# A change to a kernel

A Trainium2 kernel in raw Bass. Each change is traced through the code before it is run; then its result is given, and at the end why.

## The inputs

From the reference program:

~~~python
D_MODEL = 1024
BATCH = 1
SEQ = 256
DEPTH = 1
ATT_HEADS = 8
ATT_HEAD_DIM = 64
ATT_WIDTH = ATT_HEADS * ATT_HEAD_DIM
MOBA_BLOCK = 256
MOBA_TOPK = 3
MOBA_QBLOCK = 16
ROPE_THETA = 10000.0
HGRN_HEADS = 4
HGRN_KEY_DIM = 128
HGRN_VAL_DIM = 128
HGRN_FDIM = HGRN_HEADS * HGRN_KEY_DIM
HGRN_VDIM = HGRN_HEADS * HGRN_VAL_DIM
HGRN_CHUNK = 64
N_EXPERTS = 32
TOP_K = 4
D_EXPERT = 1024
SWIGLU_LIMIT = 7.0
SWIGLU_ALPHA = 1.702
MOE_BLOCK = 128
RMS_EPS = 1e-6
NEG = -1e30
IN_WIDTHS = [ATT_WIDTH, ATT_WIDTH, ATT_WIDTH,
             HGRN_FDIM, HGRN_FDIM, HGRN_VDIM, HGRN_VDIM,
             D_MODEL, D_MODEL]
D_IN = sum(IN_WIDTHS)
IN_SPLITS = list(np.cumsum(IN_WIDTHS)[:-1].tolist())
kernel_name = 'hybrid_moba_hgrn2_moe_block'
_drawn_inputs = setup_inputs
def setup_inputs(seed: int = 0) -> dict:
    key = jax.random.key(seed)
    ks = jax.random.split(key, 16)
    f32 = jnp.float32
    nrm = lambda k, shape, s: jax.random.normal(k, shape, f32) * s
    return {
        'x': jax.random.normal(ks[0], (BATCH, SEQ, D_MODEL), f32),
        'norm1_w': 1.0 + nrm(ks[1], (DEPTH, D_MODEL), 0.02),
        'w_in': nrm(ks[2], (DEPTH, D_MODEL, D_IN), D_MODEL ** -0.5),
        'moba_up': nrm(ks[3], (DEPTH, ATT_WIDTH, D_MODEL), ATT_WIDTH ** -0.5),
        'hgrn_lb_logits': nrm(ks[4], (DEPTH + 1, HGRN_FDIM), 0.1),
        'hgrn_norm_w': 1.0 + nrm(ks[5], (DEPTH, HGRN_VDIM), 0.02),
        'hgrn_up': nrm(ks[6], (DEPTH, HGRN_VDIM, D_MODEL), HGRN_VDIM ** -0.5),
        'w_out': nrm(ks[7], (DEPTH, D_MODEL, D_MODEL), D_MODEL ** -0.5),
        'norm2_w': 1.0 + nrm(ks[8], (DEPTH, D_MODEL), 0.02),
        'router_w': nrm(ks[9], (DEPTH, D_MODEL, N_EXPERTS), D_MODEL ** -0.5),
        'router_b': nrm(ks[10], (DEPTH, N_EXPERTS), 0.01),
        'w_gate_up': nrm(ks[11], (DEPTH, N_EXPERTS, D_MODEL, 2 * D_EXPERT), D_MODEL ** -0.5),
        'b_gate_up': nrm(ks[12], (DEPTH, N_EXPERTS, 2 * D_EXPERT), 0.01),
        'w_down': nrm(ks[13], (DEPTH, N_EXPERTS, D_EXPERT, D_MODEL), D_EXPERT ** -0.5),
        'b_down': nrm(ks[14], (DEPTH, N_EXPERTS, D_MODEL), 0.01),
        'final_norm_w': 1.0 + nrm(ks[15], (D_MODEL,), 0.02),
    }
def setup_inputs(seed=0):
    import zlib
    import numpy as np
    out = dict(_drawn_inputs(seed))
    spreads = {}
    factors = {'hgrn_lb_logits': 3.13,
     'hgrn_norm_w': 2.697,
     'b_gate_up': 8.0,
     'b_down': 8.0,
     'final_norm_w': 2.867}
    for name, (base, spread) in spreads.items():
        noise = np.random.default_rng([zlib.crc32(name.encode()), seed]).standard_normal(out[name].shape)
        drawn = base * np.exp(spread * noise) if base else spread * noise
        out[name] = __import__('jax').numpy.asarray(drawn.astype(out[name].dtype))
    for name, factor in factors.items():
        out[name] = (out[name] * factor).astype(out[name].dtype)
    return out
~~~

## The kernel

This version passes the check below. Parts that the changes do not touch are left out, as marked.

~~~python
import concourse.bass as bass
from concourse import mybir
from contextlib import ExitStack
F32 = mybir.dt.float32
F32R = mybir.dt.float32r
I32 = mybir.dt.int32
ALU = mybir.AluOpType
ACT = mybir.ActivationFunctionType
AX = mybir.AxisListType
P = 128
T = 256
TT = T // P
D = 1024
KD = D // P
HEADS, DH = 8, 64
GH, GK = 4, 128
CHUNK = 64
E = 32
TOPK = 4
CAP = 64
# ... lines 21 to 25 left out
BANKS = 8
# ... lines 27 to 31 left out
QA, KA, VA, QB, FB, IB, GB, GA0, GA1, GB0, GB1 = range(11)
LEVELS = [6, 5, 4, 3, 2, 1, 0]
NMASK = 7
DIAG = 6
# ... lines 36 to 46 stand in the diff
def lo_done(what, j):
    n = AT_PIECE[what, j]
# ... lines 49 to 67 stand in the diff
    return u
UNITS = bank_units()
AT_UNIT = {name: n for n, (name, _) in enumerate(UNITS)}
# ... lines 71 to 73 left out
    return who, sum(1 for _, w in UNITS[:n + 1] if w == who)
class Steps:
    def __init__(self, eng, own):
        self.eng, self.own, self.count, self.last = eng, own, {}, None
    def did(self, ins, sem=None, by=1):
        sem = self.own if sem is None else sem
        key = sem.name
        self.count[key] = self.count.get(key, 0) + by
        ins.then_inc(sem, by)
        self.last = (sem, self.count[key])
    def settle(self):
        self.eng.wait_ge(*self.last)
def hybrid_block(nc, A, out):
    ctx = ExitStack()
    with ctx:
        def sb(name, shape, dt=F32):
            return ctx.enter_context(nc.sbuf_tensor(name, shape, dt))
        def sem(name):
            return ctx.enter_context(nc.semaphore(name))
# ... lines 93 to 115 left out
        XN = sb("XN", [P, TT, D])
        M = sb("M", [P, 13 * 1024])
        S = sb("S", [P, 8, 4096])
        X = sb("X", [P, TT, D])
        CST = sb("CST", [P, 1152])
        MSK = sb("MSK", [P, NMASK, CHUNK], I32)
        ROWS = sb("ROWS", [32, P])
        COLS = sb("COLS", [P, 32])
        SMALL = sb("SMALL", [P, 640])
        ident, ucum = CST[:, 0:128], CST[:, 128:256]
# ... lines 126 to 134 left out
        def page(n, c=1):
            return SF[:, 1024 * n:1024 * (n + c)]
        qraw, kraw, rt1, rt2 = page(0), page(1), page(2), page(3)
        qs, kf, bcum, sgq = page(4), page(5), page(6), page(7)
        PT = page(4, 3).rearrange("p (h c) -> p h c", h=HEADS)
# ... lines 140 to 147 stand in the diff
            return M[:, 1024 * n:1024 * (n + c)]
        QKT = mpage(0, 2).rearrange("p (a j t) -> p a j t", a=2, j=4)
        qT, kT = QKT[:, 0], QKT[:, 1]
        VI = mpage(2, 2).rearrange("p (a t n) -> p a t n", a=2, t=TT)
        va, ib = VI[:, 0], VI[:, 1]
# ... lines 153 to 159 stand in the diff
        RB = mpage(6)[:, 256:256 + E]
        lgT = mpage(6)[0:E, 512:512 + T]
# ... lines 162 to 176 left out
        def h3(ap):
            return ap.rearrange("p (h t) -> p h t", h=GH)
        n1w = COLS[:, 0:8]
        lbrow0, lbrow1, hnw = COLS[:, 8:12], COLS[:, 12:16], COLS[:, 16:20]
        n2w = SMALL[:, 616:624]
        ss, rstd, eps = SMALL[:, 0:2], SMALL[:, 2:4], SMALL[:, 4:5]
        rroot = SMALL[:, 5:7]
# ... lines 184 to 205 left out
        def raw_part(what, j, lo=False):
# ... lines 207 to 213 left out
        def bank(name):
            return PS[AT_UNIT[name] % BANKS]
# ... lines 216 to 221 left out
        drained_by = {"act": sem("drained_by_act"), "dve": sem("drained_by_dve")}
        act_step, dve_step, pool_step = sem("act_step"), sem("dve_step"), sem("pool_step")
        pool_ready = sem("pool_ready")
        eps_ready, root_ready, xn_ready = sem("eps_ready"), sem("root_ready"), sem("xn_ready")
        f_ready, logf_ready, sgq_ready = sem("f_ready"), sem("logf_ready"), sem("sgq_ready")
        dec_in_ready, dec_ready = sem("dec_in_ready"), sem("dec_ready")
        lb_in_ready, lb_ready = sem("lb_in_ready"), sem("lb_ready")
        diff_ready, decay_ready, kq_ready, kx_ready, qk_ready = (
            sem(n) for n in ("diff_ready", "decay_ready", "kq_ready", "kx_ready", "qk_ready"))
        q_roped, k_roped = sem("q_roped"), sem("k_roped")
        dx_ready, dx_exp, mix_step = sem("dx_ready"), sem("dx_exp"), sem("mix_step")
        round_moved, fin_step = sem("round_moved"), sem("fin_step")
        smax_ready, exp_ready, prob_ready = sem("smax_ready"), sem("exp_ready"), sem("prob_ready")
        osq_ready, rms_ready, sig_ready, yb_ready, mix_ready = (
            sem(n) for n in ("osq_ready", "rms_ready", "sig_ready", "yb_ready", "mix_ready"))
# ... lines 237 to 242 left out
        ident_loaded = sem("ident_loaded")
        hi_ready, lo_ready = sem("hi_ready"), {"dve": sem("lo_ready_dve"), "pool": sem("lo_ready_pool")}
# ... lines 245 to 250 stand in the diff
        weights_used = sem("weights_used")
        selw_ready = sem("selw_ready")
# ... lines 253 to 259 left out
        def filled(eng, name):
            eng.wait_ge(bank_filled, AT_UNIT[name] + 1)
        def wait_drained(eng, name):
            who, n = drained(name)
            eng.wait_ge(drained_by[who], n)
# ... lines 265 to 283 left out
        def form_lo(eng, tensor_tensor, what, j):
            n = AT_PIECE[what, j]
            eng.wait_ge(hi_ready, n + 1)
            tensor_tensor(raw_part(what, j, lo=True), raw_part(what, j), hi_part(PIECES[n][3]),
                          ALU.subtract).then_inc(lo_ready[PIECES[n][2]], 1)
        block = ctx.enter_context(nc.Block())
        @block.sync
        def _(sp):
# ... lines 292 to 369 left out
            for n, (tt, half) in enumerate(((0, 0), (0, 1), (1, 0))):
                c = slice(512 * half, 512 * half + 512)
                sp.wait_ge(out_ready, n + 1)
                sp.dma_start(out[0, tt * P:(tt + 1) * P, c], XN[:, tt, c]).then_inc(out_stored, 16)
            sp.wait_ge(out_stored, 16 * 2 * TT)
        @block.gpsimd
        def _(pool):
            st = Steps(pool, pool_step)
            st.did(nc.gpsimd.memset(reset, 1.0))
            st.settle()
# ... lines 380 to 389 stand in the diff
                    t1 = rt1[:, 512 * tt:512 * tt + 512].rearrange("p (h f c) -> p h f c", h=HEADS, f=2)
                    t2 = rt2[:, 512 * tt:512 * tt + 512].rearrange("p (h f c) -> p h f c", h=HEADS, f=2)
# ... lines 392 to 394 left out
                    for f in range(2):
                        nc.gpsimd.tensor_tensor(t1[:, :, f, :], r4[:, :, f, :], cs, ALU.mult)
                        ins = nc.gpsimd.tensor_tensor(t2[:, :, f, :], r4[:, :, 1 - f, :], sn, ALU.mult)
                    st.did(ins)
# ... lines 399 to 406 stand in the diff
            for r0, n, name in ((0, 8, "norm1_w"), (8, 8, "hgrn_lb_logits"), (16, 4, "hgrn_norm_w")):
                se.dma_start(ROWS[r0:r0 + n, :], A[name].rearrange("a (r c) -> (a r) c", c=P)).then_inc(small_loaded, 16)
            with nc.allow_non_contiguous_dma(reason="8-byte pieces, once"):
                se.dma_start(n2w.rearrange("p (s k) -> p s k", k=2),
                             A["norm2_w"].rearrange("l (s p k) -> p (l s) k", p=P, k=2)).then_inc(n2w_loaded, 16)
            def root(dst, src, scale):
                return nc.scalar.activation(dst, src, ACT.Sqrt, bias=eps, scale=scale)
# ... lines 414 to 422 left out
            def copy_out(name, dst, src=None):
                filled(se, name)
                st.did(nc.scalar.copy(dst, bank(name)[:] if src is None else src), drained_by["act"])
            def round_hi(what, j):
                n = AT_PIECE[what, j]
                if PIECES[n][4]:
                    filled(se, PIECES[n][4])
# ... lines 430 to 491 stand in the diff
                name, dst, j = gates[n]
# ... lines 493 to 543 stand in the diff
            for j in range(4):
                if j == 3:
# ... lines 546 to 552 left out
            for n in range(2):
                for tt in range(TT):
# ... lines 555 to 558 left out
                    if n == 0:
                        st.did(nc.scalar.activation(ssb[:, tt:tt + 1], ssp[:, tt, 0:1], ACT.Identity, bias=eps,
                                                    scale=1.0 / D))
# ... lines 562 to 609 left out
            for tt in range(TT):
                se.wait_ge(moe_done, tt + 1)
                for n in range(2):
# ... lines 613 to 617 left out
                    if n == 0:
                        done += 1
                        nc.scalar.activation(ssb[:, tt:tt + 1], ssp[:, tt, 0:1], ACT.Identity, bias=eps,
                                             scale=1.0 / D).then_inc(act_step, 1)
                se.wait_ge(act_step, done)
                nc.scalar.activation(rroot[:, tt:tt + 1], ssp[:, tt, 1:2], ACT.Sqrt, bias=ssb[:, tt:tt + 1],
                                     scale=1.0 / D).then_inc(root3_ready, 1)
            se.wait_ge(rstd_ready, 2)
            nc.scalar.activation(XN[:, 1, 512:1024], XN[:, 1, 512:1024], ACT.Copy, scale=rstd[:, 1:2]).then_inc(act_step, 1)
            se.wait_ge(act_step, done + 1)
            se.dma_start(out[0, P:2 * P, 512:1024], XN[:, 1, 512:1024]).then_inc(out_stored, 16)
        @block.vector
        def _(ve):
            st = Steps(ve, dve_step)
            v = nc.vector
# ... lines 633 to 662 stand in the diff
            st.did(v.tensor_tensor(hT_lo, HT1, hT_hi, ALU.subtract), hT_lo_ready)
            ve.wait_ge(lb_ready, 1)
# ... lines 665 to 668 left out
            st.did(v.tensor_scalar(oml, lb, -1.0, 1.0, ALU.mult, ALU.add))
# ... lines 670 to 675 stand in the diff
                st.did(v.tensor_scalar(bcum[:, c], kf[:, c], oml[:, h:h + 1], lb[:, h:h + 1], ALU.mult, ALU.add), f_ready if h == GH - 1 else None)
# ... lines 677 to 690 stand in the diff
            st.settle()
            def differences(n):
                lv = LEVELS[n]
                h = 1 << lv
                if n >= 2:
                    ve.wait_ge(kq_ready, n - 1)
# ... lines 697 to 705 stand in the diff
                    b3 = bcum.rearrange("p (b t) -> p b t", t=2 * h)
                    st.did(v.tensor_tensor(d3, b3, b3[:, :, h - 1:h].to_broadcast([P, n_b, 2 * h]), ALU.subtract),
                           diff_ready)
            def factors(n):
                lv = LEVELS[n]
                h = 1 << lv
                ve.wait_ge(decay_ready, n + 1)
                if n >= 2:
                    filled(ve, f"L{LEVELS[n - 2]}")
                kq4, d4, k4, q4 = (a.rearrange("p (b f t) -> p b f t", f=2, t=h)
# ... lines 716 to 729 stand in the diff
                ve.wait_ge(dec_ready, 1)
# ... lines 731 to 778 stand in the diff
                st.did(v.reduce_max(mx[:, 1:2], s[:, 128:384], AX.X))
                st.settle()
# ... lines 781 to 809 stand in the diff
                st.did(v.scalar_tensor_tensor(out=oT[:, c], in0=oT[:, c], scalar=hnw[:, h:h + 1], in1=rms[:, c],
                                              op0=ALU.mult, op1=ALU.mult))
            ve.wait_ge(sig_ready, 1)
# ... lines 813 to 818 stand in the diff
                c = slice(512 * j, 512 * j + 512)
                filled(ve, f"mu{j}")
                drain(f"mu{j}", v.tensor_tensor(flat[:, c], bank(f"mu{j}")[:], gaT[:, c], ALU.mult))
                if j == 0:
                    ve.wait_ge(o_hi_ready, 1)
# ... lines 824 to 826 left out
            for j in range(4):
                c = slice(512 * j, 512 * j + 512)
                ve.wait_ge(sig_ready, 3)
                filled(ve, f"hu{j}")
                drain(f"hu{j}", v.tensor_tensor(gbT[:, c], bank(f"hu{j}")[:], gbT[:, c], ALU.mult))
# ... lines 832 to 1013 left out
        def _(pe):
            mm, tr = nc.tensor.matmul, nc.tensor.transpose
            n_unit = [0]
            def begin(name):
                assert UNITS[n_unit[0]][0] == name, (name, UNITS[n_unit[0]])
                if n_unit[0] >= BANKS:
                    wait_drained(pe, UNITS[n_unit[0] - BANKS][0])
                return bank(name)
            def end(ins):
                ins.then_inc(bank_filled, 1)
                n_unit[0] += 1
# ... lines 1025 to 1053 left out
            end(tr(begin("rows")[:, 0:20], ROWS[0:20, :], ident[0:20, 0:20]))
            for tt in range(TT):
# ... lines 1056 to 1061 stand in the diff
                who, n = lo_done(what, j)
                pe.wait_ge(lo_ready[who], n)
            def split_T(name, what, j, hi=hT_hi, lo=hT_lo, lo_there=(hT_lo_ready, 1), kn=KD):
                ps = begin(name)
                n = AT_PIECE[what, j]
                w_h, w_l = hi_part(PIECES[n][3]), raw_part(what, j, lo=True)
                pe.wait_ge(hi_ready, n + 1)
                for a in range(2):
                    for w, x in ((w_h, hi), (w_l, hi), (w_h, lo)):
                        if a == 0 and w is w_l:
                            wait_lo(what, j)
                        if a == 0 and x is lo:
                            pe.wait_ge(*lo_there)
                        for k in range(kn):
                            ins = mm(ps[:, T * a:T * a + T], w[:, k, P * a:P * a + P], x[:, k, :],
                                     start=(k == 0 and w is w_h and x is hi), stop=(k == kn - 1 and x is lo))
                end(ins)
            def split(name, what, tt, hi=hT_hi, lo=hT_lo, lo_there=(hT_lo_ready, 1)):
# ... lines 1080 to 1083 left out
                rows = slice(P * tt, P * tt + P)
# ... lines 1085 to 1087 left out
                wait_lo(what, 1)
# ... lines 1089 to 1093 left out
                             stop=(k == KD - 1))
                end(ins)
# ... lines 1096 to 1105 stand in the diff
                    lhs, rhs = h3(kf), h3(qs)
                elif name == "X":
                    pe.wait_ge(kx_ready, 1)
                    lhs = rhs = h3(KX)
                else:
                    n = LEVELS.index(int(name[1]))
                    pe.wait_ge(kq_ready, n + 1)
                    lhs = rhs = h3(KQ[n % 2])
                ps = begin(name)
                C = CHUNK
                for h in range(GH):
                    if name == "X":
# ... lines 1118 to 1124 stand in the diff
                            for o in (0, C):
                                c = slice(P * b + o, P * b + o + C)
# ... lines 1127 to 1146 stand in the diff
                        for tt in range(TT):
# ... lines 1148 to 1190 stand in the diff
                for a in range(2):
                    for q, k, c in ((0, 0, 0), (1, 1, 128), (1, 0, 256)):
# ... lines 1193 to 1198 left out
            wait_drained(pe, "ya1")
            for j in range(4):
                split_T(f"mu{j}", "mu", j, ya_hi, ya_lo, (ya_lo_ready, 2), kn=4)
            pe.wait_ge(o_hi_ready, 1)
# ... lines 1203 to 1417 left out
    for lv in range(6):
# ... lines 1419 to 1436 left out
~~~

## The check

Each version is built for the chip and then run in the instruction-level simulator with its race detector on. The run must end, and the outputs must be finite and agree with the reference within bounds. A version can fail by a data race, a semaphore race, a deadlock, NaN or inf, wrong values, a read of memory that it has not written, or a refusal by the build. The simulator fills memory that was never written with NaN and refuses most reads of bytes that still belong to an earlier tile.

## Change 1, to the kernel above

~~~diff
--- before.py
+++ after.py
@@ -36,11 +36,12 @@
 LOADS = [FB, QB, QA, KA, VA, IB, GB, GA0, GA1, GB0, GB1, "mu", "hu", "wo0", "wo1"]
 GATES = [("g0", GB, 0), ("g1", GB, 1)] + [(f"ga{j}", GA0 + j // 2, j % 2) for j in range(4)] + \
     [(f"gb{j}", GB0 + j // 2, j % 2) for j in range(4)]
-PIECES = [(FB, 1, "dve", ("C", 0), None), (QB, 0, "dve", ("C", 1), None), (QB, 1, "dve", ("C", 0), "f1")] + \
-    [(QA, j, "dve", ("A", j), None) for j in range(2)] + [(KA, j, "pool", ("B", j), None) for j in range(2)] + \
-    [(VA, j, "dve", ("A", j), "qa1") for j in range(2)] + [(IB, j, "pool", ("B", j), "ka1") for j in range(2)] + \
-    [(what, j, "dve", ("A", j), "va1" if n < 2 else GATES[n - 2][0]) for n, (_, what, j) in enumerate(GATES)] + \
-    [("mu", j, "pool", ("Q", j), f"gb{2 + j // 2}") for j in range(4)] + \
+PIECES = [(FB, 1, "dve", ("C", 0), None), (QB, 0, "dve", ("C", 1), None)] + \
+    [(QA, j, "dve", ("A", j), None) for j in range(2)] + [(QB, 1, "dve", ("C", 0), "f1")] + \
+    [(KA, j, "dve", ("B", j), None) for j in range(2)] + [(VA, j, "dve", ("A", j), "qa1") for j in range(2)] + \
+    [(IB, j, "dve", ("B", j), "ka1") for j in range(2)] + \
+    [(what, j, "dve", ("A", j % 2), "va1" if n < 2 else GATES[n - 2][0]) for n, (_, what, j) in enumerate(GATES)] + \
+    [("mu", j, "dve", ("Q", j), f"gb{2 + j // 2}") for j in range(4)] + \
     [("hu", j, "dve", ("Q", j), f"mu{j}") for j in range(4)] + \
     [("wo1", j, "dve", ("A", j), f"hu{2 * j + 1}") for j in range(2)]
 AT_PIECE = {(p[0], p[1]): n for n, p in enumerate(PIECES)}
@@ -49,19 +50,20 @@
     who = PIECES[n][2]
     return who, sum(1 for p in PIECES[:n + 1] if p[2] == who)
 def bank_units():
-    u = [("rows", "dve")] + [(f"xT{tt}{j}", "dve") for tt in range(TT) for j in range(2)]
+    u = [("rows", "dve")] + [(f"xT{tt}{j}", "act" if j else "dve") for tt in range(TT) for j in range(2)]
     u += [("f0", "act"), ("f1", "act"), ("q0", "dve"), ("q1", "dve")]
-    u += [("qa0", "act"), ("qa1", "act"), ("ka0", "act"), ("ka1", "act")]
-    u += [("D", "dve"), ("X", "dve"), ("L6", "dve"), ("va0", "act"), ("L5", "dve"), ("L4", "dve"), ("va1", "act")]
-    u += [("L3", "dve"), ("L2", "dve"), ("ib0", "act"), ("L1", "dve"), ("L0", "dve"), ("ib1", "act")]
-    u += [("qT0", "act"), ("qT1", "act"), ("kT0", "act"), ("kT1", "act")]
-    fill = ["g0", "g1", "ga0", "ga1", "ga2", "ga3", "gb0", "gb1", "gb2", "gb3"]
-    for h in range(HEADS):
-        u += [(f"sc{h}", "dve"), (fill[h], "act")] if h else [(fill[0], "act"), ("sc0", "dve")]
-        if h >= 1:
-            u += [(f"pT{h - 1}", "act")]
-    u += [("o0", "act"), ("o1", "act"), (fill[8], "act"), ("pT7", "act"), ("ms0", "act"), ("ms1", "act")]
-    u += [("ya0", "act"), ("ya1", "act"), (fill[9], "act")]
+    u += [("qa0", "act"), ("D", "dve"), ("qa1", "act"), ("L6", "act"), ("X", "act")]
+    u += [("ka0", "act"), ("L5", "dve"), ("ka1", "act"), ("L4", "dve"), ("va0", "act"), ("L3", "dve"), ("va1", "act")]
+    u += [("L2", "dve"), ("ib0", "act"), ("L1", "dve"), ("ib1", "act"), ("L0", "dve"), ("g0", "act"), ("g1", "act")]
+    u += [("o0", "act"), ("o1", "act"), ("qT0", "act"), ("qT1", "act"), ("ga0", "act"), ("kT0", "act"), ("kT1", "act")]
+    fill = iter(["ga1", "ga2", "ga3", "gb0", "gb1"])
+    u += [(next(fill), "act")]
+    for h in range(0, HEADS, 2):
+        u += [(f"sc{h}", "dve"), (f"sc{h + 1}", "dve")]
+        u += [(f"pT{h - 2}", "act"), (f"pT{h - 1}", "act")] if h else []
+        u += [(next(fill), "act")]
+    u += [("ms0", "act"), ("ms1", "act"), (f"pT{HEADS - 2}", "act"), (f"pT{HEADS - 1}", "act"), ("gb2", "act")]
+    u += [("ya0", "act"), ("ya1", "act"), ("gb3", "act")]
     u += [(f"mu{j}", "dve") for j in range(4)] + [(f"hu{j}", "dve") for j in range(4)]
     u += [(n, "dve") for n in ("wo00", "wo10", "wo01", "wo11", "h2T00", "h2T01", "rt0", "h2T10", "h2T11", "rt1", "rt", "pos", "all",
                               "wT")]
@@ -140,8 +142,8 @@
         DD = [page(8), page(9)]
         KQ = [page(10), page(11)]
         KX = page(12)
-        logf = page(13)
-        AT = page(14).rearrange("p (b h t) -> p b h t", b=2, h=GH)
+        logf = page(3)
+        AT = page(14).rearrange("p (g f t) -> p g f t", g=2 * GH, f=2)
         CT = page(15)[:, 0:512].rearrange("p (h t) -> p h t", h=GH)
         gT, oT, sq, rms = page(9), page(12), page(13), page(8)
         def mpage(n, c=1):
@@ -153,7 +155,7 @@
         mixT = mpage(2, 2).rearrange("p (k t) -> p k t", k=KD)
         HT = mpage(4, 2).rearrange("p (k t) -> p k t", k=KD)
         HT1 = mpage(8, 2).rearrange("p (k t) -> p k t", k=KD)
-        SM = mpage(6)[:, 0:768].rearrange("p (b c) -> p b c", b=2)
+        SM = mpage(6, 2)[:, 0:1536].rearrange("p (b c) -> p b c", b=4)
         reset = mpage(7)
         gaT, gbT = mpage(8, 2), mpage(10, 2)
         RW = mpage(6)[:, 0:KD * E].rearrange("p (k e) -> p k e", k=KD)
@@ -245,6 +247,7 @@
         hT_hi_ready, hT_lo_ready = sem("hT_hi_ready"), sem("hT_lo_ready")
         mix_hi_ready, mix_lo_ready = sem("mix_hi_ready"), sem("mix_lo_ready")
         ya_lo_ready, o_ready, o_hi_ready = sem("ya_lo_ready"), sem("o_ready"), sem("o_hi_ready")
+        o_upper, hT_ready = sem("o_upper"), sem("hT_ready")
         first_loaded, cst_loaded, router_loaded = sem("first_loaded"), sem("cst_loaded"), sem("router_loaded")
         slot_loaded = [sem(f"slot_loaded{s}") for s in range(SLOTS)]
         last_loaded = sem("last_loaded")
@@ -380,10 +383,8 @@
             nc.gpsimd.memset(reset.rearrange("p (c t) -> p c t", t=CHUNK)[:, :, 0:1], 0.0).then_inc(pool_ready, 1)
             nc.gpsimd.memset(page(14), 0.0).then_inc(pool_ready, 1)
             pool.wait_ge(cst_loaded, 16)
+            wait_drained(pool, "L2")
             for raw, units, done in ((qraw, "qa", q_roped), (kraw, "ka", k_roped)):
-                if units == "qa":
-                    for j in range(2):
-                        form_lo(pool, nc.gpsimd.tensor_tensor, KA, j)
                 for tt in range(TT):
                     wait_drained(pool, f"{units}{tt}")
                     r4 = raw[:, 512 * tt:512 * tt + 512].rearrange("p (h f c) -> p h f c", h=HEADS, f=2)
@@ -399,8 +400,6 @@
                     st.settle()
                     nc.gpsimd.tensor_tensor(r4[:, :, 0, :], t1[:, :, 0, :], t2[:, :, 0, :], ALU.subtract)
                     st.did(nc.gpsimd.tensor_tensor(r4[:, :, 1, :], t1[:, :, 1, :], t2[:, :, 1, :], ALU.add), done)
-            for what, j in ((IB, 0), (IB, 1), ("mu", 0), ("mu", 1), ("mu", 2), ("mu", 3)):
-                form_lo(pool, nc.gpsimd.tensor_tensor, what, j)
         @block.scalar
         def _(se):
             st = Steps(se, act_step)
@@ -430,62 +429,72 @@
                 m = LOADS.index(what)
                 se.wait_ge(w_loaded[m % RING], 16 * (m // RING + 1))
                 st.did(nc.scalar.copy(hi_part(PIECES[n][3]), raw_part(what, j)), hi_ready)
+            wait_drained(se, "rows")
+            for tt in range(TT):
+                filled(se, f"xT{tt}1")
+                for a in range(4):
+                    ins = nc.scalar.activation(HT1[:, 4 + a, P * tt:P * tt + P], bank(f"xT{tt}1")[:, P * a:P * a + P],
+                                               ACT.Copy, scale=n1w[:, 4 + a:5 + a])
+                st.did(ins, drained_by["act"])
+            wait_drained(se, "xT10")
             wait_drained(se, "xT11")
             st.did(nc.scalar.copy(hT_hi, HT1), hT_hi_ready)
             round_hi(FB, 1)
+            round_hi(QB, 0)
             filled(se, "f0")
             st.did(nc.scalar.activation(kf[:, 0:512], bank("f0")[:], ACT.Sigmoid), drained_by["act"])
-            round_hi(QB, 0)
+            for j in range(2):
+                round_hi(QA, j)
             filled(se, "f1")
             st.did(nc.scalar.activation(kf[:, 512:1024], bank("f1")[:], ACT.Sigmoid), drained_by["act"])
             round_hi(QB, 1)
-            for j in range(2):
-                round_hi(QA, j)
+            se.wait_ge(f_ready, 1)
+            st.did(nc.scalar.activation(logf[:], bcum[:], ACT.Ln), logf_ready)
             for j in range(2):
                 filled(se, f"q{j}")
                 st.did(nc.scalar.activation(sgq[:, 512 * j:512 * j + 512], bank(f"q{j}")[:], ACT.Sigmoid), sgq_ready)
                 if j == 0:
                     for i in range(2):
                         round_hi(KA, i)
-            se.wait_ge(f_ready, 1)
-            st.did(nc.scalar.activation(logf[:], bcum[:], ACT.Ln), logf_ready)
             def decays(n):
                 lv = LEVELS[n]
                 h = 1 << lv
                 d4 = DD[n % 2].rearrange("p (b f t) -> p b f t", f=2, t=h)
+                late = bcum.rearrange("p (b f t) -> p b f t", f=2, t=h) if lv == 6 else d4
                 se.wait_ge(diff_ready, n + 1)
                 nc.scalar.activation(d4[:, :, 0, :], d4[:, :, 0, :], ACT.Exp, scale=-1.0)
-                st.did(nc.scalar.activation(d4[:, :, 1, :], d4[:, :, 1, :], ACT.Exp), decay_ready)
+                st.did(nc.scalar.activation(d4[:, :, 1, :], late[:, :, 1, :], ACT.Exp), decay_ready)
             se.wait_ge(dec_in_ready, 1)
             bl = h3(bcum)[:, :, CHUNK - 1:T:CHUNK]
             st.did(nc.scalar.activation(dec.rearrange("p (c h) -> p h c", c=2), bl[:, :, 1:3], ACT.Exp), dec_ready)
             decays(0)
+            decays(1)
             se.wait_ge(dx_ready, 1)
-            dx = h3(KX)[:, :, CHUNK:3 * CHUNK]
-            st.did(nc.scalar.activation(dx, dx, ACT.Exp), dx_exp)
-            decays(1)
+            dx = h3(KX)
+            nc.scalar.activation(dx[:, :, CHUNK:2 * CHUNK], dx[:, :, CHUNK:2 * CHUNK], ACT.Exp)
+            st.did(nc.scalar.activation(dx[:, :, 2 * CHUNK:3 * CHUNK], h3(bcum)[:, :, 2 * CHUNK:3 * CHUNK], ACT.Exp), dx_exp)
             copy_out("qa0", qraw[:, 0:512])
+            decays(2)
             copy_out("qa1", qraw[:, 512:1024])
             for j in range(2):
                 round_hi(VA, j)
+            se.wait_ge(pool_ready, 2)
+            copy_out("L6", AT[0:CHUNK, :, 1, :], bank("L6")[0:CHUNK, :].rearrange("p (g t) -> p g t", t=CHUNK))
+            copy_out("X", CT.rearrange("p h t -> p (h t)"))
             copy_out("ka0", kraw[:, 0:512])
+            decays(3)
+            decays(4)
             copy_out("ka1", kraw[:, 512:1024])
-            decays(2)
             for j in range(2):
                 round_hi(IB, j)
             copy_out("va0", va[:, 0, :])
-            decays(3)
-            decays(4)
-            copy_out("va1", va[:, 1, :])
             decays(5)
             decays(6)
+            copy_out("va1", va[:, 1, :])
             for j in range(2):
                 round_hi(GB, j)
             copy_out("ib0", ib[:, 0, :])
             copy_out("ib1", ib[:, 1, :])
-            for name, dst in (("qT0", qT), ("qT1", qT), ("kT0", kT), ("kT1", kT)):
-                j = int(name[2])
-                copy_out(name, dst[:, 2 * j:2 * j + 2, :].rearrange("p a t -> p (a t)"))
             gates = [("g0", gT, 0), ("g1", gT, 1)] + [(f"ga{j}", gaT, j) for j in range(4)] + \
                 [(f"gb{j}", gbT, j) for j in range(4)]
             def gate_out(n):
@@ -493,51 +502,64 @@
                 copy_out(name, dst[:, 512 * j:512 * j + 512])
             def exps(h):
                 se.wait_ge(smax_ready, h + 1)
-                s = SM[:, h % 2, :]
+                s = SM[:, h % 4, :]
                 nc.scalar.activation(s[:, 0:128], s[:, 0:128], ACT.Exp, bias=nmx[:, 2 * h:2 * h + 1], scale=SCALE,
                                      accum_out=rsum[:, 2 * h:2 * h + 1])
                 st.did(nc.scalar.activation(s[:, 128:384], s[:, 128:384], ACT.Exp, bias=nmx[:, 2 * h + 1:2 * h + 2],
                                             scale=SCALE, accum_out=rsum[:, 2 * h + 1:2 * h + 2]), exp_ready)
-            for h in range(HEADS):
-                if h >= 1:
-                    round_hi(*GATES[h + 1][1:])
-                exps(h)
-                gate_out(h)
-                if h >= 1:
-                    copy_out(f"pT{h - 1}", PT[:, h - 1, :], bank(f"pT{h - 1}")[:, 0:384])
-            round_hi(*GATES[9][1:])
+            def transposed_out(u, dst):
+                for j in range(2):
+                    copy_out(f"{u}{j}", dst[:, 2 * j:2 * j + 2, :].rearrange("p a t -> p (a t)"))
+            def probs_out(h):
+                copy_out(f"pT{h}", PT[:, h, :], bank(f"pT{h}")[:, 0:384])
+            se.wait_ge(kq_ready, len(LEVELS))
+            for n in range(2):
+                gate_out(n)
+                round_hi(*GATES[n + 2][1:])
             for j in range(2):
                 filled(se, f"o{j}")
                 nc.scalar.activation(sq[:, 512 * j:512 * j + 512], bank(f"o{j}")[:], ACT.Square).then_inc(osq_ready, 1)
                 st.did(nc.scalar.copy(oT[:, 512 * j:512 * j + 512], bank(f"o{j}")[:]), drained_by["act"])
-            gate_out(8)
-            copy_out("pT7", PT[:, 7, :], bank("pT7")[:, 0:384])
-            filled(se, "pT7")
+            transposed_out("qT", qT)
+            gate_out(2)
+            round_hi(*GATES[4][1:])
+            transposed_out("kT", kT)
+            gate_out(3)
+            for h in range(0, HEADS, 2):
+                round_hi(*GATES[5 + h // 2][1:])
+                exps(h)
+                exps(h + 1)
+                if h:
+                    probs_out(h - 2)
+                    probs_out(h - 1)
+                gate_out(4 + h // 2)
+            round_hi(*GATES[9][1:])
+            for j in range(2):
+                filled(se, f"ms{j}")
+                st.did(root(rms[:, 512 * j:512 * j + 512], bank(f"ms{j}")[:], 1.0 / GK), drained_by["act"])
+            probs_out(6)
+            probs_out(7)
             for dst, src in ((RW.rearrange("p (s k) e -> p s (k e)", k=2),
                               A["router_w"].rearrange("l (s p k) e -> p (l s) (k e)", p=P, k=2)),
                              (RB, A["router_b"].to_broadcast([P, E]))):
                 se.dma_start(dst, src).then_inc(router_loaded, 16)
-            for j in range(2):
-                filled(se, f"ms{j}")
-                st.did(root(rms[:, 512 * j:512 * j + 512], bank(f"ms{j}")[:], 1.0 / GK), drained_by["act"])
+            st.did(nc.scalar.activation(sq[:], gT[:], ACT.Sigmoid), sig_ready)
+            st.did(nc.scalar.activation(gaT[:], gaT[:], ACT.Sigmoid), sig_ready)
+            gate_out(8)
             for j in range(2):
                 round_hi("mu", j)
-            filled(se, "ms1")
-            st.did(nc.scalar.activation(sq[:], gT[:], ACT.Sigmoid), sig_ready)
             for j in range(2):
                 filled(se, f"ya{j}")
                 st.did(nc.scalar.copy(ya_hi[:, 2 * j:2 * j + 2, :].rearrange("p a t -> p (a t)"), bank(f"ya{j}")[:]),
                        drained_by["act"])
-            st.did(nc.scalar.activation(gaT[:], gaT[:], ACT.Sigmoid), sig_ready)
+            se.wait_ge(o_ready, 1)
+            st.did(nc.scalar.copy(o_hi.rearrange("p k t -> p (k t)"), oT), o_hi_ready)
             gate_out(9)
             st.settle()
             for j in range(2, 4):
                 round_hi("mu", j)
             st.did(nc.scalar.activation(gbT[:], gbT[:], ACT.Sigmoid), sig_ready)
-            round_hi("hu", 0)
-            se.wait_ge(o_ready, 1)
-            st.did(nc.scalar.copy(o_hi.rearrange("p k t -> p (k t)"), oT), o_hi_ready)
-            for j in range(1, 4):
+            for j in range(4):
                 round_hi("hu", j)
             round_hi("wo1", 0)
             filled(se, "mu3")
@@ -633,30 +655,30 @@
             def drain(name, ins):
                 st.did(ins, drained_by["dve"])
             st.did(v.memset(eps, EPS), eps_ready)
+            def unit_norm(tt):
+                ve.wait_ge(root_ready, tt + 1)
+                st.did(v.reciprocal(rstd[:, tt:tt + 1], rroot[:, tt:tt + 1]))
+                st.settle()
+                st.did(v.tensor_scalar(XN[:, tt, :], X[:, tt, :], rstd[:, tt:tt + 1], None, ALU.mult), xn_ready)
+            unit_norm(0)
             filled(ve, "rows")
             drain("rows", v.tensor_copy(COLS[:, 0:20], bank("rows")[:, 0:20]))
             st.settle()
             lbm = SMALL[:, 600:604]
-            e1 = SMALL[:, 604:608]
             st.did(v.tensor_tensor(lbm, lbrow0, lbrow1, ALU.max))
             st.settle()
             st.did(v.tensor_tensor(lbrow0, lbrow0, lbm, ALU.subtract))
             st.did(v.tensor_tensor(lbrow1, lbrow1, lbm, ALU.subtract))
             st.settle()
             st.did(v.tensor_tensor(lbd, lbrow1, lbrow0, ALU.subtract), lb_in_ready)
+            unit_norm(1)
             def weighted_T(name, tt, j, w, dst):
                 filled(ve, name)
                 drain(name, v.tensor_tensor(dst[:, 4 * j:4 * j + 4, P * tt:P * tt + P],
                                             bank(name)[:].rearrange("p (k t) -> p k t", k=4),
                                             w[:, 4 * j:4 * j + 4].unsqueeze(2).to_broadcast([P, 4, P]), ALU.mult))
             for tt in range(TT):
-                ve.wait_ge(root_ready, tt + 1)
-                st.did(v.reciprocal(rstd[:, tt:tt + 1], rroot[:, tt:tt + 1]))
-                st.settle()
-                st.did(v.tensor_scalar(XN[:, tt, :], X[:, tt, :], rstd[:, tt:tt + 1], None, ALU.mult), xn_ready)
-            for tt in range(TT):
-                for j in range(2):
-                    weighted_T(f"xT{tt}{j}", tt, j, n1w, HT1)
+                weighted_T(f"xT{tt}0", tt, 0, n1w, HT1)
             def lo(what, j):
                 form_lo(ve, v.tensor_tensor, what, j)
             ve.wait_ge(hT_hi_ready, 1)
@@ -670,6 +692,8 @@
             st.settle()
             lo(FB, 1)
             lo(QB, 0)
+            for j in range(2):
+                lo(QA, j)
             wait_drained(ve, "f1")
             for h in range(GH):
                 c = slice(T * h, T * h + T)
@@ -677,14 +701,11 @@
             st.settle()
             st.did(v.tensor_scalar(kf[:], bcum[:], -1.0, 1.0, ALU.mult, ALU.add))
             lo(QB, 1)
-            for j in range(2):
-                lo(QA, j)
-            for j in range(2):
+            def silu(j):
                 ve.wait_ge(sgq_ready, j + 1)
                 c = slice(512 * j, 512 * j + 512)
                 drain(f"q{j}", v.tensor_tensor(qs[:, c], bank(f"q{j}")[:], sgq[:, c], ALU.mult))
-            ve.wait_ge(drained_by["dve"], st.count[drained_by["dve"].name])
-            st.did(v.tensor_scalar(SMALL[:, 608:609], eps, 1.0, None, ALU.mult), qk_ready)
+            st.settle()
             ve.wait_ge(logf_ready, 1)
             ve.wait_ge(pool_ready, 1)
             st.did(v.tensor_tensor_scan(bcum[:], reset, logf[:], 0.0, ALU.mult, ALU.add), dec_in_ready)
@@ -697,9 +718,9 @@
                 if lv == 6:
                     d4 = DD[n % 2].rearrange("p (b f t) -> p b f t", f=2, t=h)
                     b4 = bcum.rearrange("p (b f t) -> p b f t", f=2, t=h)
-                    v.tensor_tensor(d4[:, :, 0, :], b4[:, :, 0, :], b4[:, :, 0, h - 1:h].to_broadcast([P, 8, h]),
-                                    ALU.subtract)
-                    st.did(v.tensor_copy(d4[:, :, 1, :], b4[:, :, 1, :]), diff_ready)
+                    n_b = 1024 // (2 * h)
+                    st.did(v.tensor_tensor(d4[:, :, 0, :], b4[:, :, 0, :], b4[:, :, 0, h - 1:h].to_broadcast([P, n_b, h]),
+                                           ALU.subtract), diff_ready)
                 else:
                     n_b = 1024 // (2 * h)
                     d3 = DD[n % 2].rearrange("p (b t) -> p b t", t=2 * h)
@@ -716,14 +737,15 @@
                                    for a in (KQ[n % 2], DD[n % 2], kf, qs))
                 v.tensor_tensor(kq4[:, :, 0, :], k4[:, :, 0, :], d4[:, :, 0, :], ALU.mult)
                 st.did(v.tensor_tensor(kq4[:, :, 1, :], q4[:, :, 1, :], d4[:, :, 1, :], ALU.mult), kq_ready)
+            def cross_differences():
+                b3, dx = h3(bcum), h3(KX)
+                C = CHUNK
+                st.did(v.tensor_tensor(dx[:, :, C:2 * C], b3[:, :, 2 * C - 1:2 * C].to_broadcast([P, GH, C]),
+                                       b3[:, :, C:2 * C], ALU.subtract), dx_ready)
             def cross_factors():
-                kx, kq, b3, k3, q3 = (h3(a) for a in (KX, KQ[0], bcum, kf, qs))
+                kx, kq, k3, q3 = (h3(a) for a in (KX, KQ[0], kf, qs))
                 dx = h3(KX)
                 C = CHUNK
-                st.settle()
-                v.tensor_tensor(dx[:, :, C:2 * C], b3[:, :, 2 * C - 1:2 * C].to_broadcast([P, GH, C]), b3[:, :, C:2 * C],
-                                ALU.subtract)
-                st.did(v.tensor_copy(dx[:, :, 2 * C:3 * C], b3[:, :, 2 * C:3 * C]), dx_ready)
                 ve.wait_ge(dx_exp, 1)
                 v.tensor_tensor(kx[:, :, C:2 * C], k3[:, :, C:2 * C], dx[:, :, C:2 * C], ALU.mult)
                 v.tensor_tensor(kx[:, :, 2 * C:3 * C], q3[:, :, 2 * C:3 * C], dx[:, :, 2 * C:3 * C], ALU.mult)
@@ -731,48 +753,48 @@
                 v.tensor_tensor(kx[:, :, 0:C], kq[:, :, 0:C], dec[:, 0:4].unsqueeze(2).to_broadcast([P, GH, C]), ALU.mult)
                 st.did(v.tensor_tensor(kx[:, :, 3 * C:4 * C], kq[:, :, 3 * C:4 * C],
                                        dec[:, 4:8].unsqueeze(2).to_broadcast([P, GH, C]), ALU.mult), kx_ready)
-            halves = AT.rearrange("p b h t -> p (b h) t")
             def take_level(name, m):
                 filled(ve, name)
-                for o in (0, CHUNK):
-                    r = slice(o, o + CHUNK)
-                    ins = v.copy_predicated(halves[r, :, r], MSK[r, m, :].unsqueeze(1).to_broadcast([CHUNK, 8, CHUNK]),
-                                            bank(name)[r, :].rearrange("p (b t) -> p b t", t=CHUNK))
-                drain(name, ins)
+                drain(name, v.copy_predicated(AT[:, :, 0, :], MSK[:, m, :].unsqueeze(1).to_broadcast([P, 8, CHUNK]),
+                                              bank(name)[:].rearrange("p (g t) -> p g t", t=CHUNK)))
                 st.settle()
-            def take_level6():
-                filled(ve, "L6")
-                for b in range(2):
-                    src = bank("L6")[CHUNK * b:CHUNK * b + CHUNK, 0:GH * CHUNK].rearrange("p (h t) -> p h t", h=GH)
-                    ins = v.tensor_copy(AT[0:CHUNK, b, :, CHUNK:P], src)
-                drain("L6", ins)
-                st.settle()
+            silu(0)
             differences(0)
             differences(1)
+            lo(KA, 0)
+            silu(1)
+            ve.wait_ge(drained_by["dve"], st.count[drained_by["dve"].name])
+            st.did(v.tensor_scalar(SMALL[:, 608:609], eps, 1.0, None, ALU.mult), qk_ready)
+            lo(KA, 1)
+            cross_differences()
             factors(0)
+            factors(1)
+            differences(2)
+            st.settle()
             cross_factors()
             ve.wait_ge(lmask_loaded, 16)
             ve.wait_ge(pool_ready, 2)
-            factors(1)
+            take_level("D", DIAG)
+            factors(2)
             for j in range(2):
                 lo(VA, j)
-            take_level("D", DIAG)
-            filled(ve, "X")
-            drain("X", v.tensor_copy(CT.rearrange("p h t -> p (h t)"), bank("X")[:]))
-            for n in range(len(LEVELS)):
+            for n in range(1, len(LEVELS)):
                 if n + 2 < len(LEVELS):
                     differences(n + 2)
-                if LEVELS[n] == 6:
-                    take_level6()
-                else:
-                    take_level(f"L{LEVELS[n]}", LEVELS[n])
+                take_level(f"L{LEVELS[n]}", LEVELS[n])
                 if n + 2 < len(LEVELS):
                     factors(n + 2)
+                if n == 2:
+                    for j in range(2):
+                        lo(IB, j)
+                if n == 4:
+                    for j in range(2):
+                        lo(GB, j)
             def softmax_max(h):
                 filled(ve, f"sc{h}")
-                if h >= 2:
-                    filled(ve, f"pT{h - 2}")
-                s = SM[:, h % 2, :]
+                if h >= 4:
+                    filled(ve, f"pT{h - 4}")
+                s = SM[:, h % 4, :]
                 drain(f"sc{h}", v.tensor_tensor(s, bank(f"sc{h}")[:, 0:384], amask, ALU.add))
                 st.settle()
                 st.did(v.reduce_max(mx[:, 0:1], s[:, 0:128], AX.X))
@@ -781,29 +803,25 @@
                 st.did(v.tensor_scalar(nmx[:, 2 * h:2 * h + 2], mx, -SCALE, None, ALU.mult), smax_ready)
             def softmax_norm(h):
                 ve.wait_ge(exp_ready, h + 1)
-                s = SM[:, h % 2, :]
+                s = SM[:, h % 4, :]
                 st.did(v.reciprocal(rinv[:, 2 * h:2 * h + 2], rsum[:, 2 * h:2 * h + 2]))
                 st.settle()
                 v.tensor_scalar(s[:, 0:128], s[:, 0:128], rinv[:, 2 * h:2 * h + 1], None, ALU.mult)
                 st.did(v.tensor_scalar(s[:, 128:384], s[:, 128:384], rinv[:, 2 * h + 1:2 * h + 2], None, ALU.mult),
                        prob_ready)
-            lo(GB, 0)
-            lo(GB, 1)
-            for h in range(HEADS):
+            for n in range(2, 5):
+                lo(*GATES[n][1:])
+            for h in range(0, HEADS, 2):
                 softmax_max(h)
-                if h >= 1:
-                    lo(*GATES[h + 1][1:])
+                softmax_max(h + 1)
                 softmax_norm(h)
+                softmax_norm(h + 1)
+                lo(*GATES[5 + h // 2][1:])
             lo(*GATES[9][1:])
             for j in range(2):
                 wait_drained(ve, f"ms{j}")
                 c = slice(512 * j, 512 * j + 512)
                 st.did(v.reciprocal(rms[:, c], rms[:, c]))
-            wait_drained(ve, "ya1")
-            for j in range(2):
-                st.did(v.tensor_tensor(ya_lo[:, 2 * j:2 * j + 2, :].rearrange("p a t -> p (a t)"), bank(f"ya{j}")[:],
-                                       ya_hi[:, 2 * j:2 * j + 2, :].rearrange("p a t -> p (a t)"), ALU.subtract),
-                       ya_lo_ready)
             ve.wait_ge(dve_step, st.count[dve_step.name])
             for h in range(GH):
                 c = slice(T * h, T * h + T)
@@ -813,6 +831,15 @@
             st.did(v.tensor_tensor(sq[:], sq[:], gT[:], ALU.mult))
             st.settle()
             st.did(v.tensor_tensor(oT[:], oT[:], sq[:], ALU.mult), o_ready)
+            for j in range(2):
+                lo("mu", j)
+            wait_drained(ve, "ya1")
+            for j in range(2):
+                st.did(v.tensor_tensor(ya_lo[:, 2 * j:2 * j + 2, :].rearrange("p a t -> p (a t)"), bank(f"ya{j}")[:],
+                                       ya_hi[:, 2 * j:2 * j + 2, :].rearrange("p a t -> p (a t)"), ALU.subtract),
+                       ya_lo_ready)
+            for j in range(2, 4):
+                lo("mu", j)
             flat = mixT.rearrange("p k t -> p (k t)")
             ve.wait_ge(sig_ready, 2)
             for j in range(4):
@@ -1056,6 +1083,7 @@
                 pe.wait_ge(xn_ready, tt + 1)
                 for j in range(2):
                     transposed(f"xT{tt}{j}", tt, j)
+            wait_drained(pe, "xT10")
             wait_drained(pe, "xT11")
             proj_T("f0", FB, 0, HT1)
             def wait_lo(what, j):
@@ -1096,10 +1124,6 @@
             split_T("f1", FB, 1)
             for j in range(2):
                 split_T(f"q{j}", QB, j)
-            for tt in range(TT):
-                split(f"qa{tt}", QA, tt)
-            for tt in range(TT):
-                split(f"ka{tt}", KA, tt)
             def level(name):
                 if name == "D":
                     pe.wait_ge(qk_ready, 1)
@@ -1118,7 +1142,8 @@
                         ins = mm(ps[:, P * h:P * h + P], lhs[:, h, 0:P], rhs[:, h, P:T], start=True, stop=True)
                     elif name == "L6":
                         for b in range(2):
-                            ins = mm(ps[C * b:C * b + C, C * h:C * h + C], lhs[:, h, P * b:P * b + C],
+                            c = C * (GH * b + h)
+                            ins = mm(ps[0:C, c:c + C], lhs[:, h, P * b:P * b + C],
                                      rhs[:, h, P * b + C:P * b + P], start=True, stop=True)
                     else:
                         for b in range(2):
@@ -1127,20 +1152,7 @@
                                 ins = mm(ps[o:o + C, C * (GH * b + h):C * (GH * b + h) + C], lhs[:, h, c], rhs[:, h, c],
                                          start=True, stop=True)
                 end(ins)
-            for name in ("D", "X", "L6"):
-                level(name)
-            split("va0", VA, 0)
-            level("L5")
-            level("L4")
-            split("va1", VA, 1)
-            level("L3")
-            level("L2")
-            split("ib0", IB, 0)
-            level("L1")
-            level("L0")
-            split("ib1", IB, 1)
-            for raw, u, roped in ((qraw, "qT", q_roped), (kraw, "kT", k_roped)):
-                pe.wait_ge(roped, TT)
+            def turned(raw, u):
                 for j in range(2):
                     ps = begin(f"{u}{j}")
                     for a in range(2):
@@ -1148,43 +1160,86 @@
                             c = 512 * tt + P * (2 * j + a)
                             ins = tr(ps[:, T * a + P * tt:T * a + P * tt + P], raw[:, c:c + P], ident)
                     end(ins)
+            def scores(h):
+                both = begin(f"sc{h}"), bank(f"sc{h + 1}")
+                if AT_UNIT[f"sc{h + 1}"] >= BANKS:
+                    wait_drained(pe, UNITS[AT_UNIT[f"sc{h + 1}"] - BANKS][0])
+                for c, q, k in ((0, 0, 0), (128, 1, 1), (256, 1, 0)):
+                    for f, ps in enumerate(both):
+                        r = slice(64 * f, 64 * f + 64)
+                        ins = mm(ps[:, c:c + P], qT[r, h // 2, P * q:P * q + P], kT[r, h // 2, P * k:P * k + P],
+                                 start=True, stop=True)
+                        if c == 256:
+                            if f:
+                                assert begin(f"sc{h + 1}") is not None
+                            end(ins)
             def probs_T(h):
                 ps = begin(f"pT{h}")
                 pe.wait_ge(prob_ready, h + 1)
                 for a in range(3):
-                    ins = tr(ps[:, P * a:P * a + P], SM[:, h % 2, P * a:P * a + P], ident)
+                    ins = tr(ps[:, P * a:P * a + P], SM[:, h % 4, P * a:P * a + P], ident)
                 end(ins)
+            def recurrent_out(j):
+                ps = begin(f"o{j}")
+                heads = [(T * a, 2 * j + a, slice(P * (2 * j + a), P * (2 * j + a) + P)) for a in range(2)]
+                for o, h, c in heads:
+                    for b in range(2):
+                        mm(ps[:, o + P * b:o + P * b + P], ib[0:CHUNK, b, c],
+                           AT[0:CHUNK, GH * b + h].rearrange("p f t -> p (f t)"), start=(o == 0 and b == 0), stop=True,
+                           skip_group_check=True)
+                for o, h, c in heads:
+                    ins = mm(ps[:, o + P:o + T], ib[:, 0, c], CT[:, h, :], start=False, stop=True, skip_group_check=True)
+                ins.then_inc(o_upper, 1)
+                pe.wait_ge(o_upper, j + 1)
+                for o, h, c in heads:
+                    for b in range(2):
+                        ins = mm(ps[:, o + P * b + CHUNK:o + P * b + P], ib[CHUNK:P, b, c],
+                                 AT[CHUNK:P, GH * b + h, 0, :], start=False, stop=True, skip_group_check=True)
+                end(ins)
+            split("qa0", QA, 0)
+            level("D")
+            split("qa1", QA, 1)
+            level("L6")
+            level("X")
+            split("ka0", KA, 0)
+            level("L5")
+            split("ka1", KA, 1)
+            level("L4")
+            split("va0", VA, 0)
+            level("L3")
+            split("va1", VA, 1)
+            level("L2")
+            split("ib0", IB, 0)
+            level("L1")
+            split("ib1", IB, 1)
+            level("L0")
             split_T(*GATES[0])
-            wait_drained(pe, "kT1")
-            for h in range(HEADS):
-                ps = begin(f"sc{h}")
-                r = slice(64 * (h % 2), 64 * (h % 2) + 64)
-                for c, q, k in ((0, 0, 0), (128, 1, 1), (256, 1, 0)):
-                    ins = mm(ps[:, c:c + P], qT[r, h // 2, P * q:P * q + P], kT[r, h // 2, P * k:P * k + P],
-                             start=True, stop=True)
-                end(ins)
-                if h >= 1:
-                    split_T(*GATES[h])
-                if h >= 1:
-                    probs_T(h - 1)
+            split_T(*GATES[1])
             wait_drained(pe, "ib1")
             wait_drained(pe, "L0")
             wait_drained(pe, "X")
-            for j in range(2):
-                ps = begin(f"o{j}")
-                for a in range(2):
-                    h = 2 * j + a
-                    c = slice(P * h, P * h + P)
-                    mm(ps[:, T * a:T * a + P], ib[:, 0, c], AT[:, 0, h, :], start=True, stop=True)
-                    mm(ps[:, T * a + P:T * a + T], ib[:, 1, c], AT[:, 1, h, :], start=True, stop=False)
-                    ins = mm(ps[:, T * a + P:T * a + T], ib[:, 0, c], CT[:, h, :], start=False, stop=True)
-                end(ins)
-            split_T(*GATES[8])
-            probs_T(7)
+            recurrent_out(0)
+            recurrent_out(1)
+            pe.wait_ge(q_roped, TT)
+            turned(qraw, "qT")
+            split_T(*GATES[2])
+            pe.wait_ge(k_roped, TT)
+            turned(kraw, "kT")
+            split_T(*GATES[3])
+            wait_drained(pe, "kT1")
+            for h in range(0, HEADS, 2):
+                scores(h)
+                if h:
+                    probs_T(h - 2)
+                    probs_T(h - 1)
+                split_T(*GATES[4 + h // 2])
             for j in range(2):
                 ps = begin(f"ms{j}")
                 pe.wait_ge(osq_ready, j + 1)
                 end(mm(ps[:], ones, sq[:, 512 * j:512 * j + 512], start=True, stop=True))
+            probs_T(6)
+            probs_T(7)
+            split_T(*GATES[8])
             wait_drained(pe, "pT7")
             for j in range(2):
                 ps = begin(f"ya{j}")
~~~

### Trace

1. Hunks in order.
 - `PIECES`/`AT_PIECE`: new piece order, all owned by "dve".
 - `bank_units`: new unit order and drainers.
 - `logf` page 13→3; `AT` viewed as (g f t).
 - `SM` grows to four 384-wide buffers over mpage 6–7.
 - Semaphores `o_upper`, `hT_ready` added.
 - Pool: waits for L2 drained; all `form_lo` removed.
 - ACT: drains xT01/xT11, L6 and X; new order of decays, gates, exps, `o_hi`.
 - DVE: `unit_norm`, `silu`, `cross_differences`, full-height `take_level`, paired softmax, new `lo` order.
 - PE: L6 to partitions 0:64, `scores` in pairs, `recurrent_out`, new unit order.

2. Units, numbered: rows 0, xT 1–4, f0 5, f1 6, q0 7, q1 8, qa0 9, D 10, qa1 11, L6 12, X 13, ka0 14, L5 15, ka1 16, L4 17, va0 18, L3 19, va1 20, L2 21, ib0 22, L1 23, ib1 24, L0 25, g0 26, g1 27, o0 28, o1 29, qT 30–31, ga0 32, kT 33–34, ga1 35, sc0 36, sc1 37, ga2 38, sc2 39, sc3 40, pT0 41, pT1 42, ga3 43, and so on to ms0 54, ms1 55, pT6 56, pT7 57, gb2 58, ya 59–60, gb3 61. `fill` has five names and five `next` calls. The printed PE calls follow this order, so the assert in `begin` holds as far as printed.

3. Do drain counts agree with each engine's order? ACT drains xT01, xT11, f0, f1, qa0, qa1, L6, X, ka0, ka1, va0, va1, ib0, ib1, g0, g1, o0, o1, qT, ga0, kT, ga1, ga2, pT0, pT1, ga3, pT2, pT3, gb0, pT4, pT5, gb1, ms, pT6, pT7, gb2, ya, gb3. That is the "act" subsequence. DVE drains rows, xT00, xT10, q0, q1, D, L5..L0, sc0..sc7, mu, hu: the "dve" subsequence up to hu. Counts agree.

4. Piece order: FB1 0, QB0 1, QA 2–3, QB1 4, KA 5–6, VA 7–8, IB 9–10, GB 11–12, GATES[n] at 11+n, mu 21–24. ACT's `round_hi` calls run in exactly this order, and so do DVE's `lo` calls (IB at n==2, GB at n==4, GATES 2–4, then 5..8, then 9, mu). The single `lo_ready["dve"]` count is right. Reuse guards: QB1 over C0 waits f1; VA waits qa1; IB waits ka1; GATES[n] waits GATES[n-2], the last reader of the same A slot. PE waits for lo before finishing a unit, so the guard covers DVE's read of hi too.

5. Start-up. ACT's `HT1` writes use `n1w` after `wait_drained(se, "rows")`. `hT_hi` waits for xT10 (dve) and xT11 (act), so both writers of HT1 are done, and PE's f0 waits for the same two. DVE now does `unit_norm(0)` before the lb difference. Would ACT want `lb_in_ready` before its first root? The root loop lies in lines 414 to 422, left out; nothing printed shows such a cycle.

6. `logf = page(3)` is also `rt2`. ACT writes it, the scan reads it, and Pool writes rt2 only after L2 is drained, many DVE instructions past the scan. Pool's wait closes it. Ln now runs before q0 and q1, and where the hi slots "C" lie is left out. Within the printed code, DD is written before `silu(1)`, but KQ and KX only after it.

7. Level pipeline, by hand. DVE: silu(0), differences 0 and 1, KA0, silu(1), qk_ready, KA1, cross difference, factors 0 and 1, differences(2). ACT: decays 0 and 1, dx, qa0, decays(2). differences(2) waits kq_ready ≥ 1, which also orders `cross_factors`' read of KQ[0] after factors(0). D follows qa0; factors(2) waits L6 filled, and L6 (bank 4) needs only xT11 drained and kq_ready 1. ACT drains L6 and X after VA rounding; VA lo on DVE needs nothing later. Loop n=1: L5 (bank 7, q0 drained) after ka0; factors(3) needs decays(3), after the ka0 copy. n=3: L3 after va0 (bank 2, D drained); factors(5) needs decays(5), after va0. n=4: GB hi comes after the va1 copy, and va1 needs bank 4 (L6), drained earlier. n=6: L0 needs kq_ready 7, already given at n=4. No cycle.

8. lv 6: DVE writes only f=0 of DD[0]; ACT writes f=1 from bcum after `dec_in_ready`. Factors read after decay_ready 1, so every byte is written. KX 2C:3C likewise comes from ACT before `dx_exp`.

9. AT. Pool zeroes page 14; both ACT and DVE wait pool_ready 2. L6 puts columns C*(GH*b+h) into g=GH*b+h, f=1, rows 0:64; `take_level` fills f=0 for all partitions, with the same g. Bytes are disjoint. Only PSUM partitions 0:64 of L6 are read, and those are written.

10. `recurrent_out`. The first matmul alone has start, M=128, so the Trainium skill's PSUM page gives a clear of the whole bank over four quadrants. The other three first writes find clear bits and overwrite; CT and the lower rows then add. The columns match: the upper half covers both f, the lower only +64..+128, where the AT rows 64: data lives. Rows 0:64 and 64:128 are different row tiles on one bank, which that page forbids at once. `pe.wait_ge(o_upper, j + 1)` waits for the last CT matmul; the TensorE page of the Trainium skill says matmuls complete in program order, so all upper ones are finished. o0 and o1 are banks 4 and 5. ib1, L0 and X drained cover the operands, L6's copy being an earlier ACT drain.

11. `scores`: alternating row tiles go to different banks (36→4, 37→5; 39→7, 40→0). Both banks are waited for before any matmul; the later `begin` asserts n_unit after the first `end`. Legal.

12. Softmax. SM[h % 4] is reused at h=4 after pT0 is filled; PE made pT0 in the h=2 trip. `reset` in mpage 7 is last read by the scan. `mx` is rewritten by head h+1 after a settle on a later DVE instruction than the nmx read, on a strict FIFO engine. RW/RB land on mpage 6 after pT7 is filled, SM's last read. PE sc6 needs pT0 drained, done by ACT in h=2; gb1 needs GATES[7] lo, made by DVE in h=4. No cycle.

13. Tail. gT waits kq_ready 7, past the last DD[1] read. Sigmoid into sq follows ms1 filled; gaT's copies are known complete because ms0 waited for pT2 drained, later than ga3. DVE reaches o_ready needing only ms drained, GATES[9] hi and sig_ready 1, all ahead of ACT's o_ready wait; ya is drained before that wait too. `o_hi` is now written before gb3 finishes; its address is left out, so no overlap can be shown. mu2/mu3 hi follow gate 9, with DVE waiting there after ya_lo; PE's gb3 needs neither.

14. Weighing: no printed line yields a race, cycle or wrong index. The riskiest new access is the mixed row-tile accumulation in o0/o1, closed by the `o_upper` wait and the single start flag. What remains are hidden aliases (C slots against page 3, `o_hi`) and the hidden root order. The forecast is a pass.

Verdict before the run: it passes the check (chance of passing: 77 in 100).

### Result

The version passed the check. It also gave the right result on a Trainium2 chip.

## Why change 1 passed

A near version failed with a data race:

~~~text
RaceCondition: Single-core race (core 0)
WRITE(S) without proper synchronization with prior op READ(S) which is DVE instruction #25, but this WRITE is only synchronized with DVE instructions through #24.
Prior Instruction I-2005 : DVE TensorScalarPtr wait:S[f_ready]>=1 out=[dt.float32@S_set+5120:[[32768, 128], [1, 1024]]] in=[dt.float32@S_set+6144:[[32768, 128], [1, 1024]], -1, 1] op0=AluOpType.mult reverse0=False op1=AluOpType.add reverse1=False apply_transpose=False is_tensor_scalar_addr=False is_scalar_tensor_tensor=False is_tensor_tensor_scan=False negate_second_output=False  update:S[dve_step]++1
[cut]
~~~

From that version to this one:

~~~diff
--- before.py
+++ after.py
@@ -706,4 +706,5 @@
                 c = slice(512 * j, 512 * j + 512)
                 drain(f"q{j}", v.tensor_tensor(qs[:, c], bank(f"q{j}")[:], sgq[:, c], ALU.mult))
+            st.settle()
             ve.wait_ge(logf_ready, 1)
             ve.wait_ge(pool_ready, 1)
~~~

The easiest place to break is the scan that overwrites `bcum`. `st.did(v.tensor_scalar(kf[:], bcum[:], -1.0, 1.0, ALU.mult, ALU.add))` reads all of `bcum` on DVE, and `tensor_tensor_scan(bcum[:], ...)` later writes it on the same engine.

Before the change, both q products came between them, and `ve.wait_ge(drained_by["dve"], ...)` waited for the last product, a later DVE instruction than the read. The change turns the products into `silu(j)`, called after the scan, and moves that wait too. The added `st.settle()` replaces it. `form_lo` bypasses `Steps`, so `st.last` is still the `kf` instruction, and the scan waits for its `dve_step`.

The near version lacks only that line. Its `logf_ready` wait reaches back through ACT's Ln to `f_ready`, which the last write of `bcum` raises. That fits "through #24"; the unprotected read is #25, with output at 5120 (`page(5)`, `kf`) and input at 6144 (`page(6)`, `bcum`). The message does not name the writer, but the line whose addition removes the race stands directly before the scan, the next printed write of `bcum`.

The deciding rule comes from the message: the checker requires a completion wait or an explicit drain between a DVE read and a later DVE overwrite like the scan's.

The trace in hindsight. Steps 7 and 10 carry the pass, on the pipeline without a cycle and the `o_upper` wait. The trace missed the closest risk: step 6 follows `logf` through the scan but never asks what orders the scan's write of `bcum` after the `kf` read, and no step mentions the added `st.settle()`. Step 14 names the o0/o1 accumulation as riskiest, while the near version's run puts a race at the scan's neighbourhood.
Steps 5, 6 and 13 rest partly on left-out lines: the root order, the C slots and the address of `o_hi`. The passing run settles those doubts for the checker, and the chip run gave the right result.

To carry over. When a change moves work and its completion wait past an in-place overwrite on DVE, find the last DVE read of that buffer and check that a remaining wait covers that read; a wait chained through another engine may reach only the earlier write.
